# A change to a kernel

A Trainium2 kernel in Tile. Each change is traced through the code before it is run; then its result is given, and at the end why.

## The inputs

From the reference program:

~~~python
D_MODEL = 1024
BATCH = 1
SEQ = 512
DEPTH = 1
HEAD_DIM = 64
FOX_HEADS = 8
NSA_HEADS = 8
NSA_KV_GROUPS = 2
NSA_REP = NSA_HEADS // NSA_KV_GROUPS
CMP_BLOCK = 32
CMP_STRIDE = 16
CMP_HIDDEN = 256
SLC_BLOCK = 64
SLC_TOPK = 16
WINDOW = 512
Q_BLOCK = 128
REL_BUCKETS = 32
REL_MAX_DIST = 128
D_FF = 4 * D_MODEL
RMS_EPS = 1e-6
NEG_INF = -1e30
FORCED_SCORE = 1e4
SCALE = HEAD_DIM ** -0.5
FOX_W = FOX_HEADS * HEAD_DIM
NSA_W = NSA_HEADS * HEAD_DIM
KV_W = NSA_KV_GROUPS * HEAD_DIM
IN_SPLITS = (FOX_W, FOX_W, FOX_W, FOX_HEADS,
             NSA_W, KV_W, KV_W, KV_W, KV_W, KV_W, KV_W, 3 * NSA_HEADS,
             D_MODEL, D_MODEL)
IN_WIDTH = sum(IN_SPLITS)
N_META = 16
BLOCK = 128
PAD = BLOCK - N_META
WINDOW_2 = 128
A_HEADS = 8
A_KV_HEADS = 2
A_HEAD_DIM = 64
B_HEADS = 8
B_HEAD_DIM = 64
B_Q_RANK = 256
B_KV_RANK = 128
IDX_HEADS = 4
IDX_DIM = 64
TOPK_MAX = 256
N_BUCKETS = 32
MAX_DISTANCE = 128
TOTAL_HEADS = A_HEADS + B_HEADS
EPS = 1e-6
NEG = -1e30
def setup_inputs(seed=0):
    out = dict(first_inputs(seed))
    for name, value in second_inputs(seed + 1).items():
        if name != "x":
            out[name + "_2"] = value
    return out
def setup_inputs(seed=0):
    import zlib
    import numpy as np
    out = dict(_drawn_inputs(seed))
    spreads = {}
    factors = {'cmp_pe_k': 4.62,
     'b_gates_2': 8.0,
     'q_norm_g_2': 8.0,
     'kv_norm_g_2': 4.542,
     'idx_k_ln_g_2': 4.916,
     'idx_k_ln_b_2': 8.0,
     'sinks_2': 29.869,
     'rel_bias_2': 2.739,
     'ffn_norm_g_2': 3.489}
    for name, (base, spread) in spreads.items():
        noise = np.random.default_rng([zlib.crc32(name.encode()), seed]).standard_normal(out[name].shape)
        drawn = base * np.exp(spread * noise) if base else spread * noise
        out[name] = jnp.asarray(drawn.astype(out[name].dtype))
    for name, factor in factors.items():
        out[name] = (out[name] * factor).astype(out[name].dtype)
    return out
~~~

## The kernel

This version passes the check below. Parts that the changes do not touch are left out, as marked.

~~~python
from contextlib import ExitStack
import numpy as np
import concourse.bass as bass
import concourse.tile as tile
from concourse import mybir
F32 = mybir.dt.float32
F32R = mybir.dt.float32r
BF16 = mybir.dt.bfloat16
AF = mybir.ActivationFunctionType
OP = mybir.AluOpType
AX = mybir.AxisListType
PSUM = bass.MemoryType.PSUM
DRAM = bass.MemoryType.DRAM
P = 128
T = 512
D = 1024
KD = 8
# ... lines 18 to 23 stand in the diff
PTS = 384
PTW = 3 * PTS + T
F2_GROUPS = [8, 8, 6]
UKV, UQ = 6, 8
W_UB, W_ASC, W_UA = 656, 1008, 384
# ... lines 29 to 70 left out
ORDER = panel_order()
# ... lines 72 to 101 left out
    for n, src in (("brf", "w_br_fox"), ("brn", "w_br_nsa"), ("2bra", "w_branch_a_2"), ("2brb", "w_branch_b_2")):
# ... lines 103 to 147 left out
def vec_array(a):
    v = np.zeros((P, NPV), np.float32)
    def put(n, x):
# ... lines 151 to 171 left out
def shape_consts():
# ... lines 173 to 182 left out
    ident = np.eye(P, dtype=np.float32)
# ... lines 184 to 201 left out
class Core:
    def __init__(self, prog, nc):
        self.nc = nc
        self.vector, self.scalar = Engine(prog, nc.vector, "v"), Engine(prog, nc.scalar, "a")
# ... lines 206 to 212 stand in the diff
    tkp = 5, 5, 5, 0
    rsb = 0.3
    hop, rel, dl, dw = 0.23, 0.3, 1.0, 2.0
# ... lines 216 to 226 left out
        self.ev, self.open, self.end = [], {}, {}
        self.sq, self.promised = {}, set()
        self.rings, self.reads, self.left, self.seen = {}, {}, {}, set()
    def nm(self, s):
        self.cnt += 1
        return "%s_%d" % (s, self.cnt)
    def u(self, dt=F32, shape=(P, T), name="u"):
        return self.upool.tile(list(shape), dt, name=self.nm(name), tag="u", bufs=self.nu)
    def v(self, dt=F32, shape=(P, T), name="v"):
        return self.vpool.tile(list(shape), dt, name=self.nm(name), tag="v", bufs=self.nv)
    def kk(self, dt=F32):
        return self.kpool.tile([P, TK], dt, name=self.nm("kk"), tag="kk", bufs=self.nk)
    def tmp(self, dt=F32, shape=(P, T)):
# ... lines 240 to 248 left out
        return self.tpool.tile(list(shape), dt, name=self.nm("tmp"), tag="tmp", bufs=self.ntmp)
# ... lines 250 to 252 left out
    def small(self, shape, dt=F32, bufs=8):
        n = int(np.prod(shape[1:]))
        return self.cpool.tile(list(shape), dt, name=self.nm("sm"), tag="sm%d" % n, bufs=bufs)
    def ps(self, tag, steps=1):
# ... lines 257 to 261 left out
        t = self.pp.tile([P, T], F32, name=self.nm("ps" + tag), tag=tag, bufs=self.psb[tag])
# ... lines 263 to 271 left out
    def dma(self, dst, src, q=None):
# ... lines 273 to 277 left out
    def pv(self, n, k=0, w=1, rows=P):
        o = PV[n][0] + k
        return self.pvt[:rows, o:o + w]
# ... lines 281 to 283 left out
        ps = [x.tensor.name for x in aps if x.space == PSUM]
# ... lines 285 to 326 left out
        if label in self.promised:
# ... lines 328 to 331 left out
        self.ev.append(dict(t=self.time() + at, seq=self.cnt, label=label, steps=list(steps), after=after, prio=prio,
                            open=True, new=True))
# ... lines 334 to 491 left out
        def s1():
            for h, l, o in parts:
                nc.scalar.copy(h, raw[:, o:o + h.free_size()])
        def s2():
            for h, l, o in parts:
                self.lo(l, raw[:, o:o + h.free_size()], h)
# ... lines 498 to 502 left out
    def w_split_to(self, i):
        nc = self.nc
        while self.wsplit <= min(i, NPAN - 1):
            n = self.wsplit
            self.w_load_to(n)
            nm = ORDER[n]
# ... lines 509 to 513 left out
                hi = self.wpool.tile([P, 1024], F32R, name=self.nm("wh"), tag="wh", bufs=self.nwh)
                lo = self.wpool.tile([P, 1024], F32R, name=self.nm("wl"), tag="wl", bufs=self.nwh)
                def s1(hi=hi, raw=raw, w=w):
                    nc.scalar.copy(hi[:, 0:w], raw[:, 0:w])
                def s2(hi=hi, lo=lo, raw=raw, w=w, n=n):
                    e = nc.gpsimd if self.on_pool(n) else nc.vector
                    e.tensor_sub(lo[:, 0:w], raw[:, 0:w], hi[:, 0:w].bitcast(F32))
# ... lines 521 to 523 left out
    def w_get(self, name):
# ... lines 525 to 535 left out
    def hi(self, dst, src):
        self.nc.scalar.copy(dst, src)
    def lo(self, dst, src, hi):
        self.nc.vector.tensor_sub(dst, src, hi.bitcast(F32))
    def split(self, dst, src):
        self.hi(dst[0], src)
        self.lo(dst[1], src, dst[0])
    def mms(self, out, a, b, start, stop):
        self.nc.tensor.matmul(out, a, b, start=start, stop=stop, skip_group_check=True)
    def mm3(self, ps, ah, al, bh, bl, start, stop):
# ... lines 546 to 559 stand in the diff
                    self.ensure(x[2])
# ... lines 561 to 573 stand in the diff
        st = {}
        def s1():
            st["m"] = tmp()[0:rows, 0:w]
            nc.vector.tensor_scalar(st["m"], ps(), 1.0 / n, EPS, op0=OP.mult, op1=OP.add)
        def s2():
            nc.scalar.activation(out(), st["m"], AF.Ln)
            nc.scalar.activation(out(), out(), AF.Exp, scale=-0.5)
        def s3():
            m, y, a = st["m"], out(), tmp()[0:rows, 0:w]
            nc.vector.tensor_mul(a, y, y)
            nc.vector.scalar_tensor_tensor(a, a, -0.5, m, op0=OP.mult, op1=OP.mult)
            nc.vector.scalar_tensor_tensor(y, a, 1.5, y, op0=OP.add, op1=OP.mult)
# ... lines 586 to 588 left out
    def colsum(self, src, w=T):
        ps = self.ps("t")
        self.nc.tensor.matmul(ps[:, 0:w], self.ones, src, start=True, stop=True)
        return ps[:, 0:w]
    def norm(self, label, n, tiles, out, evac=None, w=T):
        self.promise(*tiles, again=True)
        st = self.sq[n] = {}
        r = {}
        def s0():
            r["ps"] = self.ps("t")[:, 0:w]
            self.nc.tensor.matmul(r["ps"], self.ones, st["sum"], start=True, stop=False)
        def s1():
            self.nc.tensor.matmul(r["ps"], self.ones, st["last"], start=False, stop=True)
        self.chain((label, "sum"), s0, after=tuple(tiles[:-1]) + (("sq", n),))
        steps = [lambda: evac(r["ps"])] if evac else self.rstd_steps(lambda: r["ps"], w, D, out=out)
        self.chain(label, s1, *steps, after=((label, "sum"), tiles[-1], ("sql", n)))
    def sq_chain(self, n, k, src, scale=None, pool=None):
        nc = self.nc
        st = self.sq[n]
# ... lines 608 to 627 left out
        def s1():
            nc.scalar.activation(dst[0], src, AF.Copy, scale=g)
        def s2():
            nc.vector.scalar_tensor_tensor(dst[1], src, g, dst[0][:].bitcast(F32), op0=OP.mult, op1=OP.subtract)
        return [s1, s2]
    def dump(self, name, src, k=None):
# ... lines 634 to 658 left out
    def scaled(self, ps, scale=None, R=None, rows=P):
        nc = self.nc
        t = self.tmp()
        R = self.R if R is None else R
# ... lines 663 to 667 left out
    def q_tile(self, label, scale, ps, put, fox=None):
        nc = self.nc
        st = {}
        def s1():
            st["t"] = self.scaled(ps, scale)
# ... lines 673 to 678 left out
        def s3():
            t = st["t"]
            res = []
            for hh in range(2):
# ... lines 683 to 686 left out
                if fox is not None:
                    qx = self.v(F32R, (68, T), name="qx")
                    self.dma(qx[0:64], qs[b:b + 64])
                    self.c_rows(label, qx, 2 * fox + hh, 2)
                res.append((qs, qx))
            put(res)
# ... lines 693 to 703 stand in the diff
                nc.tensor.transpose(pt[:, P * b:P * b + P], st["t"][:, P * b:P * b + P], self.ident)
            st["pt"] = pt[:].rearrange("p (b c) -> p b c", b=4)
        def s3():
            st["v"] = [self.v(F32R, (P, 4, P), name="vt") for _ in range(2)]
            for hh, vt in enumerate(st["v"]):
                self.hi(vt[:, :, 0:64], st["pt"][:, :, 64 * hh:64 * hh + 64])
        def s4():
# ... lines 711 to 717 stand in the diff
            self.q_tile("fq%d" % p, 0.125, ps, lambda r: self.fq.__setitem__(p, r), fox=p)
        def ev_k(j, ps):
            st = {}
            def s1():
                st["t"] = self.scaled(ps)
            def s2():
                st["k"] = [(self.v(F32R, name="ks"), self.v(F32R, (68, T), name="kl")) for _ in range(2)]
                for hh, (ks, kl) in enumerate(st["k"]):
# ... lines 726 to 739 left out
        ev, name = proj[n]
        return (name, self.dense(name, self.X, KD, ev, **k))
    def fl_evac(self, j, ps):
        nc = self.nc
        st = {}
        def s1():
            st["t"] = self.scaled(ps, rows=32)
            st["tri"] = self.v(name="tri")
            nc.scalar.dma_start(st["tri"], self.I["tri"])
# ... lines 749 to 770 left out
        def s4():
# ... lines 772 to 775 left out
        def s5():
# ... lines 777 to 789 left out
            def s1():
                st["t"] = self.scaled(ps)
# ... lines 792 to 801 left out
    def cmp_blk(self, c, kt2, out):
        nc = self.nc
        label = "blk" + c
# ... lines 805 to 815 left out
            def s2(st=st):
                st["h"] = self.v(F32R, name="blkh")
                self.hi(st["h"][:], st["f"][:])
            def s3(half=half, st=st):
                l = self.v(F32R, name="blkl")
                self.lo(l[:], st["f"][:], st["h"][:])
                out[half] = ((st["h"][:].rearrange("p (a m) -> p a m", a=8), l[:].rearrange("p (a m) -> p a m", a=8)))
            self.chain(label, s1, s2, s3, after=(c + "c",))
    def cmp_part(self, c, q, blk, acc):
        nc = self.nc
        self.ensure("blk" + c)
        wh, wl = self.w_get("w1%s%d" % (c, q))
        ps = self.ps("d")
# ... lines 829 to 841 left out
    def cmp_mlp(self, c, acc):
        nc = self.nc
        st = {}
        label = "mlp" + c
        wh, wl = self.w2[c]
# ... lines 847 to 852 left out
        def s2():
            nc.vector.tensor_mul(st["h"], st["e"], acc[c])
        def s3():
            pt = st["pt"] = self.ps("t")
            for k in range(2):
                nc.tensor.transpose(pt[:, 64 * k:64 * k + 64], st["h"][:, P * k:P * k + P], self.ident[0:64, 0:64])
# ... lines 859 to 889 left out
        self.chain(label, s1, s2, s3, f[0], f[1], f[2], after=((label, 3),))
# ... lines 891 to 894 left out
            def s1():
                st["t"] = self.scaled(ps)
            def s2():
                st["k"] = [(self.v(F32R, name="ks"), self.v(F32R, name="kl")) for _ in range(2)]
                for g, (ks, kl) in enumerate(st["k"]):
                    self.hi(ks[64 * g:64 * g + 64], st["t"][64 * g:64 * g + 64])
# ... lines 901 to 914 left out
    def gate(self, name, dst, m, mul=None, bias=None, pool=None):
# ... lines 916 to 923 left out
            def s2():
                nc.scalar.activation(st["t"], st["t"], AF.Exp, scale=-1.0, bias=0.0 if bias is None else bias)
            def s3():
                nc.scalar.activation(st["t"], st["t"], AF.Ln, bias=self.one)
# ... lines 928 to 939 left out
        return [self.apool.tile([P, PTW], F32R, name=self.nm("pt"), tag="pt%d" % x, bufs=1) for x in range(2)]
# ... lines 941 to 944 left out
                u["P"] = self.apool.tile([P, 1280], F32, name=self.nm("P"), tag="P", bufs=2)
# ... lines 946 to 953 left out
            def s3():
                nc.vector.reciprocal(l, l)
                if u.get("gate") is not None:
                    nc.vector.tensor_mul(l, l, u["gate"][:, i:i + 1])
# ... lines 958 to 965 left out
                u["pt"] = self.pt_tiles()
# ... lines 967 to 971 left out
                nc.tensor.transpose(pt[:, P * j:P * j + P], u["P"][:, o:o + P], self.ident)
# ... lines 973 to 979 left out
        hi, lo = u["pt"]
# ... lines 981 to 993 left out
    def o_done(self, h, store, label, do_split=True):
        p, hh = divmod(h, 2)
        def go(po):
            st = {}
            def s1():
                st["t"] = self.tmp()
                self.nc.scalar.copy(st["t"][0:64], po[64:128])
# ... lines 1001 to 1006 left out
            def s3():
                st["h"] = self.u(F32R, name="oh")
                self.hi(st["h"][:], self.opair[:])
# ... lines 1010 to 1013 left out
            steps = [s1, s2]
# ... lines 1015 to 1020 left out
        return tuple((label, h) for h in range(8))
# ... lines 1022 to 1024 left out
            def s1(p=p, st=st):
                st["h"] = self.u(F32R, name="oh")
                self.hi(st["h"][:], src[p][:])
            def s2(p=p, st=st):
                l = self.u(F32R, name="ol")
                self.lo(l[:], src[p][:], st["h"][:])
                dst[p] = (st["h"], l)
            self.chain(label, s1, s2)
    def cmp_bias(self):
        nc = self.nc
        self.cb = []
        for g in range(2):
# ... lines 1037 to 1040 left out
            def s0(g=g, bt=bt):
# ... lines 1042 to 1045 left out
            def s1(bt=bt, st=st):
                pb = st["p"] = self.ps("t")
                for i in range(4):
                    nc.tensor.transpose(pb[:, P * i:P * i + P], bt[:, P * i:P * i + P], self.ident)
            def s2(t=t, st=st):
                x = st["p"][:, 31:32]
                src = bass.AP(tensor=x.tensor, offset=x.offset, ap=[list(x.ap[0]), [32, 16], [-1, 32]])
                nc.scalar.copy(t[:].rearrange("p (a c) -> p a c", a=16), src)
            self.chain("cb", s0, s1, s2, after=("vad",))
    def bias_rows(self, label, oh, dst, rows, col, spans):
        nc = self.nc
        steps = []
# ... lines 1058 to 1064 left out
                    st["ps"] = ps = self.ps("s")
# ... lines 1066 to 1068 left out
                def s2(w=w, d=do + o - so, st=st):
                    nc.scalar.copy(dst[0:rows, d:d + w], st["ps"][0:rows, 0:w])
# ... lines 1071 to 1073 left out
    def cmp_unit(self, g):
# ... lines 1075 to 1077 left out
        st = {}
        label = ("pc", g)
        def s0():
            pss = st["ps"] = [self.ps("s"), self.ps("s")]
# ... lines 1082 to 1094 left out
                nc.vector.tensor_add(v[0], st["ps"][e][:, 0:256].rearrange("p (i a c) -> p i a c", i=4, a=2), v[1])
# ... lines 1096 to 1099 left out
        def s2():
            nc.scalar.activation(st["s"], st["s"], AF.Exp)
# ... lines 1102 to 1112 left out
        def s4():
            pt = st["pt"] = self.ps("t", 2)
            for i in range(4):
                nc.tensor.transpose(pt[:, P * i:P * i + P], st["s"][:, P * i:P * i + P], self.ident)
        def s5():
# ... lines 1118 to 1123 left out
        after = ("mlpk", "cb", "nq%d" % (2 * g), "nq%d" % (2 * g + 1))
        self.promise(*after)
        self.chain(label, s0, s1, s2, s3, s4, s5, s6, after=after)
    def block1_attention(self):
        nc, tc = self.nc, self.tc
        mm = nc.tensor.matmul
        with ExitStack() as c1:
            self.vpool = c1.enter_context(tc.tile_pool(name="v1", bufs=1))
            self.apool = c1.enter_context(tc.tile_pool(name="a1", bufs=1))
            self.nv = self.nv1
            self.pk = self.pk0
            self.x_load()
            tb = self.v(shape=(33, 24), name="tb")
            self.tb = [self.v(F32R, (33, 24), name="tb") for _ in range(2)]
            nc.vector.memset(tb[32:33], 1.0)
# ... lines 1139 to 1146 stand in the diff
                self.dma(t, self.I["oh"][:, T * k:T * k + T])
                oh.append(t)
            self.bias_rows("va", oh, va, 8, 0, ((0, W_UB, W_ASC),))
            self.bias_rows("v1", oh, v1, 8, 0, ((0, 0, 640),))
            self.bias_rows("v2", oh, v2, 16, 8, ((0, 0, W_UB), (W_UB, W_UB + W_ASC, W_UA)))
            self.kch = self.apool.tile([P, 64], F32R, name="kch")
            self.kcl = self.apool.tile([P, 64], F32R, name="kcl")
            self.vc = self.apool.tile([P, 2, 4, P], F32R, name="vc")
# ... lines 1155 to 1169 left out
            wh, wl = (self.v(F32R, name="w2") for _ in range(2))
# ... lines 1171 to 1207 left out
                    def s1():
                        ga[2 * m + j] = self.u(name="mga")
                        nc.scalar.copy(ga[2 * m + j], ps)
# ... lines 1211 to 1271 left out
            def s1():
                st["t"] = self.tmp()
                nc.vector.tensor_mul(st["t"], gb[k], ps)
                nc.vector.tensor_add(st["t"], st["t"], ga[k])
            def s2():
                st["h"] = self.u(F32R, name="mgh")
                self.hi(st["h"][:], st["t"][:])
            def s3():
                l = self.u(F32R, name="mgl")
                self.lo(l[:], st["t"][:], st["h"][:])
                self.merged[k] = (st["h"], l, ("mg", k))
            self.chain(("mg", k), s1, s2, s3, after=labels(k))
        yield from self.dense(name, x, 4, ev, sub=2)
# ... lines 1285 to 1298 left out
    def ffn1(self, x, after, last):
        nc = self.nc
        acc, hid = {}, {}
        def ev_a(n):
            def ev(j, ps):
                st = {}
                def s1():
                    st["r"] = self.tmp()
                    nc.scalar.activation(st["r"], ps, AF.Relu)
                def s2():
                    nc.vector.tensor_mul(st["r"], st["r"], st["r"])
                def s3():
                    st["h"] = self.v(F32R, name="hh")
                    self.hi(st["h"][:], st["r"][:])
                def s4():
# ... lines 1314 to 1318 left out
        def ev_b(m, g):
            def ev(j, ps):
                def s0():
                    acc[m] = self.v(name="acc")
                    nc.scalar.copy(acc[m], ps)
                def s1():
                    nc.vector.tensor_add(acc[m], acc[m], ps)
                def s2(src=None):
                    nc.vector.tensor_mul(acc[m], acc[m] if src is None else src, self.R2)
                    nc.vector.tensor_add(x[m], x[m], acc[m])
                steps, after_l = [[s0], [s1], [s1, s2], [lambda: s2(ps)] + (after(m) if g == 3 else [])][g], (("acc", m, g - 1),)
# ... lines 1330 to 1336 left out
        for g in range(4):
            self.stream([("a", self.dense("fa%d" % (8 * g + i), self.Xk, KD, ev_a(8 * g + i))) for i in range(8)])
            self.finish()
            if g == 0:
                self.chain("R2", lambda: nc.vector.tensor_mul(self.R2, self.R, self.R), after=("R",))
            if g == 3:
                last()
            self.stream([("b", self.dense("fb%d_%d" % (m, g), hx(g), 8, ev_b(m, g))) for m in range(8)])
            self.finish()
    def w_out(self, pre, x, after):
        nc = self.nc
        def ev(m):
            def go(j, ps):
                self.chain(("X", m), lambda: nc.vector.tensor_add(x[m], x[m], ps), *after(m))
# ... lines 1351 to 1358 stand in the diff
            for n, scale in sts:
                self.sq_chain(n, m, src, scale)
        return [a, b, sq]
    def x_load(self):
# ... lines 1363 to 1372 left out
        self.R = self.rkeep.tile([P, T], F32, name="Ra", tag="R", bufs=2)
        self.norm("R", 0, self.xl, lambda: self.R[:])
        for k in range(8):
            self.chain(("X", k), *self.x_steps(self.XD, k, x[k], self.pv("g_attn", k), [(0, None)], self.u),
                       at=3.0 + 1.0 * k)
    def dense_pair(self, names, evacs, Ms):
# ... lines 1379 to 1382 left out
        for j in range(KD + self.lag):
            for i, k in enumerate((j, j - self.lag)):
                if 0 <= k < KD:
                    self.ensure(("w", n + i))
                    x = self.Xk(k)
                    wh, wl = self.whl[n + i]
# ... lines 1389 to 1396 left out
    def block1(self):
        nc, tc = self.nc, self.tc
        self.XD, self.X, self.merged = {}, self.Xk, {}
        self.xl = tuple(("X", k) for k in range(8))
        self.block1_attention()
        with ExitStack() as c:
            self.vpool = c.enter_context(tc.tile_pool(name="vf1", bufs=1))
            self.pk = self.pk2
            self.nv = self.nvf
# ... lines 1406 to 1410 left out
            self.XD = {}
            self.R = self.rkeep.tile([P, T], F32, name="Rb", tag="R", bufs=2)
# ... lines 1413 to 1427 stand in the diff
                           after=("pb", "R1"))
            def s2():
                t = st["t"] = self.tmp()
                nc.vector.tensor_mul(t, N["R1"], N["R1"])
                nc.vector.tensor_mul(t, t, N["R"])
            def s3():
                nc.vector.tensor_mul(N["R"], N["R"], N["R1"])
            def resid(m):
                nc.vector.scalar_tensor_tensor(x[m], x[m], self.pv("g_final", m), N["R1"], op0=OP.mult, op1=OP.mult)
# ... lines 1437 to 1500 stand in the diff
                st["r"] = self.small([P, 5])
            def s4():
                nc.vector.tensor_tensor(st["k3"], st["k3"], st["r"][:].unsqueeze(2).to_broadcast([P, 5, 64]),
                                        op=OP.mult)
            def s5():
                k3 = st["k3"]
                p1, p2 = st["p"] = self.ps("t"), self.ps("t")
                for b in range(4):
                    nc.tensor.transpose(p1[0:64, P * b:P * b + P], k3[:, b], self.ident)
                nc.tensor.transpose(p2[0:64, 0:NMETA], k3[0:NMETA, 4], self.ident[0:NMETA, 0:NMETA])
            def s6():
                p1, p2 = st["p"]
                f = st["f"] = self.kk()
                g, b = self.pv("lng", rows=64), self.pv("lnb", rows=64)
                nc.vector.tensor_scalar(f[0:64, 0:NMETA], p2[0:64, 0:NMETA], g, b, op0=OP.mult, op1=OP.add)
                nc.vector.tensor_scalar(f[0:64, NMETA:TK], p1[0:64], g, b, op0=OP.mult, op1=OP.add)
            def s7():
                self.stack_k("ik", st["f"], 0, self.ik)
            self.chain("ik", s1, s2, s3,
# ... lines 1520 to 1526 stand in the diff
        st = {}
        def s1():
            st["k"] = ks, kl = self.kk(F32R), self.kk(F32R)
            self.hi(ks[b:b + 64], f[b:b + 64])
        def s2():
            ks, kl = st["k"]
            self.lo(kl[b:b + 64], f[b:b + 64], ks[b:b + 64])
            self.dma(ks[o:o + 64], ks[b:b + 64])
# ... lines 1535 to 1574 stand in the diff
            def s4():
                st["sq"], st["r"] = self.kk(), self.kk()
                nc.scalar.activation(st["sq"], st["f"], AF.Square)
            def s5():
                rs["a"] = self.colsum(st["sq"][:, 0:T], T)
                rs["b"] = self.colsum(st["sq"][:, T:TK], NMETA)
            def s6():
                nc.vector.scalar_tensor_tensor(st["f"], st["f"], self.pv("kvn"), st["r"], op0=OP.mult, op1=OP.mult)
            def s7():
                h = st["h"] = self.kk(F32R)
                self.hi(h[:], st["f"][:])
                f = st["f"]
                pt = st["pt"] = self.ps("t")
                for b in range(4):
                    nc.tensor.transpose(pt[:, P * b:P * b + P], f[:, NMETA + P * b:NMETA + P * b + P], self.ident)
                p2 = st["p2"] = self.ps("t")
                nc.tensor.transpose(p2[0:NMETA, 0:P], f[:, 0:NMETA], self.ident)
            def s8():
                l = self.kk(F32R)
                self.lo(l[:], st["f"][:], st["h"][:])
                self.ckT = (st["h"], l)
                h, l = self.mpool.tile([P, 4, P], F32R, name="ckh"), self.mpool.tile([P, 4, P], F32R, name="ckl")
# ... lines 1597 to 1607 stand in the diff
            st = {}
            dst = (self.v(F32R, name="bqh"), self.v(F32R, name="bql"))
            self.bq[k] = (dst[0], dst[1], ("bq", k))
            def s1():
                st["t"] = self.scaled(ps)
            def s2():
                nc.scalar.activation(dst[0], st["t"], AF.Copy, scale=self.pv("qn", k))
                s = st["s"] = self.v(name="bsq")
                nc.scalar.activation(s, st["t"], AF.Square)
            def s3():
                nc.vector.scalar_tensor_tensor(dst[1], st["t"], self.pv("qn", k), dst[0][:].bitcast(F32),
# ... lines 1619 to 1624 left out
            def s4():
# ... lines 1626 to 1635 left out
            def s1():
                st["t"] = self.scaled(ps, 0.125, self.Rq)
            def s2():
                st["h"] = self.u(F32R, name="qh")
                self.hi(st["h"][:], st["t"][:])
            def s3():
                l = self.u(F32R, name="ql")
                self.lo(l[:], st["t"][:], st["h"][:])
                self.qq[m] = (st["h"], l)
# ... lines 1645 to 1651 left out
        src = raw[:, T:2 * T].rearrange("p (h d) -> p h d", h=8)
# ... lines 1653 to 1675 left out
                def s1(ps=ps, n=n, st=st):
                    st["r"] = self.tmp()
                    nc.scalar.activation(st["r"][:, 0:n], ps[:, 0:n], AF.Relu)
# ... lines 1679 to 1700 left out
    def topk(self, i):
# ... lines 1702 to 1714 left out
        steps = [one] * 16 + [last] if i else [one] * 2 + [last_low]
        self.chain(("tk", i), *steps, after=(("sc", i), ("tk", i - 1)), prio=self.tkp[i])
    AOFF = [0, 144, 400, 656]
    def unA_S(self, c):
        def go(u):
# ... lines 1720 to 1724 left out
                u["P"] = self.apool.tile([P, 1344], F32, name=self.nm("P"), tag="P", bufs=2)
# ... lines 1726 to 1728 left out
            nm, l, Pt = u["m"], u["l"], u["P"]
# ... lines 1730 to 1742 left out
                def s1(d=d, w=w, p=p, i=i):
                    self.softmax_piece(d, self.back(wa[:, 0:w]), p, nm[:, i:i + 1], self.nsink[:, h:h + 1])
                def s2(p=p, i=i):
                    self.exp_piece(p, nm[:, i:i + 1], l[:, i:i + 1])
# ... lines 1747 to 1749 left out
                def s3():
                    nc.scalar.activation(es, nm, AF.Exp, bias=self.pv("sink", h))
# ... lines 1752 to 1766 left out
                u["pt"] = [t[:, 0:1024].rearrange("p (j q) -> p j q", j=4) for t in self.pt_tiles()]
# ... lines 1768 to 1785 left out
                def s1():
                    self.hi(h, src)
                    self.hi(mh[0:NMETA, 0:P], ms)
                def s2():
                    self.lo(l, src, h)
                    self.lo(ml[0:NMETA, 0:P], ms, mh[0:NMETA, 0:P])
# ... lines 1792 to 1798 left out
        hi, lo = u["pt"]
        mh, ml = self.amt
# ... lines 1801 to 1816 left out
        ps = self.ps("d", 2)
        self.mm3(ps, self.uk[0][b:b + 64, s], self.uk[1][b:b + 64, s], qh[b:b + 64], ql[b:b + 64], True, True)
        hi, lo = self.v(F32R, name="qah"), self.v(F32R, name="qal")
# ... lines 1820 to 1824 left out
    def unB_S(self, i):
        def go(u):
# ... lines 1827 to 1830 left out
                u["P"] = self.apool.tile([P, 1344], F32, name=self.nm("P"), tag="P", bufs=2)
                u["m"], u["l"] = self.small([P, 5]), self.small([P, 4])
            nm, l, Pt = u["m"], u["l"], u["P"]
# ... lines 1834 to 1849 left out
                def s1(c=c, d=d, bo=bo, m=m, mo=mo):
                    self.softmax_piece(d, self.back(u["w"][:, TK - bo - m:TK - bo]), Pt[:, mo:mo + m], nm[:, i + c:i + c + 1],
                                       3e38 if c == 0 else nm[:, i:i + 1])
# ... lines 1853 to 1855 left out
            def s2():
                self.exp_piece(p, nm[:, i + n - 1:i + n], l[:, i:i + 1])
            def s3():
                nc.vector.reciprocal(l[:, i:i + 1], l[:, i:i + 1])
# ... lines 1860 to 1866 left out
                u["pt"] = self.pt_tiles()
# ... lines 1868 to 1888 left out
        hi, lo = u["pt"]
# ... lines 1890 to 1902 left out
        ps = self.ps("d", 2)
# ... lines 1904 to 1910 left out
    def block2_attention(self):
        nc, tc = self.nc, self.tc
        with ExitStack() as c:
            self.vpool = c.enter_context(tc.tile_pool(name="v2", bufs=1))
            self.apool = c.enter_context(tc.tile_pool(name="a2", bufs=1))
            self.kpool = c.enter_context(tc.tile_pool(name="k2", bufs=1))
            self.mpool = c.enter_context(tc.tile_pool(name="m2", bufs=1))
# ... lines 1918 to 1920 left out
            self.nbg = self.mpool.tile([P, 16], F32, name="nbg")
            nc.vector.tensor_scalar_mul(self.nbg, self.pv("bga", 0, 16), -1.0)
            self.iw = self.mpool.tile([P, 4, 4], F32, name="iw")
            self.avm = self.mpool.tile([P, 2, P], F32R, name="avm")
            self.amt = (self.mpool.tile([P, T], F32R, name="amth"), self.mpool.tile([P, T], F32R, name="amtl"))
            self.cm = tuple(self.mpool.tile([P, P], F32R, name="cm" + x) for x in "hl")
            for x in (self.avm,) + self.amt + self.cm:
                nc.gpsimd.memset(x[:].bitcast(F32), 0.0)
            self.mk = self.mpool.tile([P, 1344], BF16, name="mk")
            self.sct = self.mpool.tile([P, 1344], F32, name="sct")
            self.identb = self.mpool.tile([P, P], BF16, name="identb")
# ... lines 1932 to 1938 stand in the diff
                def ev(j, ps):
                    k = 2 * m + j
                    self.chain(("bra", k), lambda: nc.vector.tensor_mul(ga[k], ga[k], ps), after=("2ga%d" % k,))
                yield from self.dense("2bra%d" % m, [oa[k] for k in range(4)], 4, ev, sub=2)
            def gate(c, m, dst):
                k = m + (8 if c == "b" else 0)
                n = "2g%s%d" % (c, m)
                return (n, self.gate(n, dst, m, bias=self.nbg[:, k:k + 1], pool=self.v if k > 13 else self.u))
# ... lines 1947 to 1984 left out
    def ffn2(self, x, after, last):
# ... lines 1986 to 1989 left out
                def s1():
                    gt[n] = self.v(name="gt")
                    nc.vector.tensor_mul(gt[n], ps, self.R)
                def s2():
                    nc.scalar.activation(gt[n], gt[n], AF.Silu)
# ... lines 1995 to 1999 left out
                def s1():
                    nc.vector.tensor_mul(gt[n], gt[n], ps)
                def s2():
                    st["h"] = self.v(F32R, name="hh")
                    self.hi(st["h"][:], gt[n][:])
# ... lines 2005 to 2010 left out
        def ev_d(m, g):
            def ev(j, ps):
                def s0():
                    acc[m] = self.v(name="acc")
                    nc.scalar.copy(acc[m], ps)
                def s1():
                    nc.vector.tensor_add(acc[m], acc[m], ps)
                def s2():
                    nc.vector.tensor_mul(acc[m], acc[m], self.R)
                    nc.vector.tensor_add(x[m], x[m], acc[m])
# ... lines 2021 to 2034 left out
            def s2():
                nc.vector.tensor_mul(acc[m][:, cs], ps, self.R[:, cs])
                nc.vector.tensor_add(x[m][:, cs], x[m][:, cs], acc[m][:, cs])
# ... lines 2038 to 2061 left out
    def block2(self):
        nc, tc = self.nc, self.tc
        self.block2_attention()
        with ExitStack() as c:
# ... lines 2066 to 2076 left out
            N, H = {}, T // 2
# ... lines 2078 to 2080 left out
                def s1():
                    nc.vector.tensor_mul(t[:, 0:H], x[m][:, cs], N["R"][:, cs])
                    nc.vector.tensor_mul(t[:, H:T], x[m + 1][:, cs], N["R"][:, cs])
                def s2():
                    nc.sync.dma_start(self.out[P * m:P * m + 2 * P, cs].rearrange("(j p) c -> p j c", j=2),
                                      t[:].rearrange("p (j c) -> p j c", j=2))
                self.chain("out", s1, s2, after=(("Rd", hb), ("xg", m, hb), ("xg", m + 1, hb)))
            def norms():
                R = N["R"] = self.rkeep.tile([P, T], F32, name="Rd", tag="R", bufs=2)
# ... lines 2090 to 2104 left out
    def build(self):
        nc, tc, ctx = self.nc, self.tc, self.ctx
        self.cpool = ctx.enter_context(tc.tile_pool(name="const", bufs=1))
        self.rkeep = ctx.enter_context(tc.tile_pool(name="rkeep", bufs=1))
# ... lines 2109 to 2112 left out
        self.pp = ctx.enter_context(tc.tile_pool(name="ps", bufs=1, space=PSUM))
# ... lines 2114 to 2117 left out
        self.cst, self.mw, self.ident = cst, cst[:, 0:T], cst[:, T:T + P]
        self.ones = self.cpool.tile([P, P], F32, name="ones")
# ... lines 2120 to 2166 left out
~~~

## The check

Each version is built for the chip and then run in the instruction-level simulator with its race detector on. The run must end, and the outputs must be finite and agree with the reference within bounds. A version can fail by a data race, a semaphore race, a deadlock, NaN or inf, wrong values, a read of memory that it has not written, or a refusal by the build. The simulator fills memory that was never written with NaN and refuses most reads of bytes that still belong to an earlier tile. Tile gives a tile its slot at its first write; tiles of one tag take their slots in the order in which the code first writes them, while other ready work may be reordered; a deadlock over slots is found when the kernel is built.

## Change 1, to the kernel above

~~~diff
--- before.py
+++ after.py
@@ -18,6 +18,7 @@
 DH = 64
 NMETA = 16
 TK = T + NMETA
+HT = TK // 2
 NEG = -1e30
 EPS = 1e-6
 NF2 = 22
@@ -206,7 +207,7 @@
         self.gpsimd, self.tensor = Engine(prog, nc.gpsimd, "p"), Engine(prog, nc.tensor, "t")
         self.sync = Engine(prog, nc.sync, "s")
 class Prog:
-    nu, nv1, nv2, nvf, nk = 34, 25, 10, 42, 7
+    nu, nv1, nv2, nvf, nk = 34, 25, 10, 41, 7
     nwr, nwh, ntmp, la = 3, 3, 4, 3
     psb = {"d": 3, "s": 2, "t": 2, "o": 1}
     early = 0.7
@@ -546,14 +547,13 @@
         self.mms(ps, ah, bh, start, False)
         self.mms(ps, ah, bl, False, False)
         self.mms(ps, al, bh, False, stop)
-    def dense(self, name, X, nk, evac, M=P, sub=1, meta=False, steps=1, tag="d"):
+    def dense(self, name, X, nk, evac, M=P, sub=1, steps=1, tag="d"):
         whl = None
         for j in range(sub):
             if whl is None:
                 whl = self.w_get(name)
             wh, wl = whl
             ps = self.ps(tag, steps)
-            pm = self.ps("s") if meta else None
             for k in range(nk):
                 x = X[k] if not callable(X) else X(k)
                 if len(x) > 2:
@@ -561,13 +561,29 @@
                 o = (j * nk + k) * M
                 a, b = wh[:, o:o + M], wl[:, o:o + M]
                 self.mm3(ps[0:M], a, b, x[0], x[1], k == 0, k == nk - 1)
-                if meta:
-                    self.mm3(pm[0:NMETA, 0:M], self.mh[:, k], self.ml[:, k], a, b, k == 0, k == nk - 1)
                 yield
-            if meta:
-                evac(j, ps, pm)
-            else:
-                evac(j, ps)
+            evac(j, ps)
+    def dense_meta(self, name, evac, M=P, tag="d"):
+        wh, wl = self.w_get(name)
+        ps = self.ps(tag), self.ps("s")
+        for k in range(KD):
+            self.X(k)
+            xh, xl = self.XM[k]
+            a, b = wh[:, k * M:k * M + M], wl[:, k * M:k * M + M]
+            for n, (w, x) in enumerate(((a, xh), (a, xl), (b, xh))):
+                for e in range(2):
+                    self.mms(ps[e][0:M, 0:HT], w, x[:, HT * e:HT * e + HT], k == 0 and n == 0, k == KD - 1 and n == 2)
+            yield
+        evac(ps)
+    def scaled_meta(self, dst, ps, rows=P, M=NMETA):
+        nc = self.nc
+        R, w = self.Rf, HT - M
+        nc.vector.tensor_mul(dst[0:rows, 0:w], ps[0][0:rows, M:HT], R[0:rows, M:HT])
+        nc.vector.tensor_mul(dst[0:rows, w:w + HT], ps[1][0:rows, 0:HT], R[0:rows, HT:TK])
+        if M:
+            m = self.small([P, M])
+            nc.vector.tensor_mul(m[0:rows], ps[0][0:rows, 0:M], R[0:rows, 0:M])
+            return m
     def rstd_steps(self, ps, w, n, rows=P, out=None, tmp=None):
         nc = self.nc
         tmp = tmp or self.tmp
@@ -693,11 +709,15 @@
         self.chain(label, s1, s2, s3, after=("R",))
     def c_rows(self, label, t, h, r):
         self.chain(label, lambda: self.dma(t[64:68], self.cscr[h, r:r + 4]), after=("fl",))
-    def v_tile(self, label, ps, put):
+    def v_tile(self, label, ps, put, meta=None):
         nc = self.nc
         st = {}
         def s1():
-            st["t"] = self.scaled(ps)
+            if meta is None:
+                st["t"] = self.scaled(ps)
+            else:
+                st["t"] = self.tmp()
+                st["m"] = self.scaled_meta(st["t"], ps)
         def s2():
             pt = self.ps("t", 2)
             for b in range(4):
@@ -711,7 +731,14 @@
             for hh, vt in enumerate(st["v"]):
                 self.lo(vt[:, :, 64:128], st["pt"][:, :, 64 * hh:64 * hh + 64], vt[:, :, 0:64])
             put(st["v"])
-        self.chain(label, s1, s2, s3, s4, after=("R",))
+        def m1():
+            st["pm"] = self.ps("t")
+            nc.tensor.transpose(st["pm"][0:NMETA, 0:P], st["m"], self.ident)
+        def m2():
+            src = st["pm"][0:NMETA, 0:P].rearrange("p (g d) -> p g d", g=2)
+            self.split((meta[0:NMETA, :, 0:64], meta[0:NMETA, :, 64:128]), src)
+        self.chain(label, s1, s2, s3, s4, *([] if meta is None else [m1, m2]),
+                   after=("R",) if meta is None else ("R", "meta"))
     def fox_proj(self, p):
         nc = self.nc
         def ev_q(j, ps):
@@ -1139,8 +1166,8 @@
             nc.sync.dma_start(tb[0:32], self.I["tbl"])
             self.chain("tb", lambda: self.hi(self.tb[0][:], tb[:]), lambda: self.lo(self.tb[1][:], tb[:], self.tb[0][:]),
                        at=18.0, prio=4)
-            v1 = self.apool.tile([8, 640], F32, name="v1")
             va, v2 = (self.apool.tile([P, PTW], F32, name="row", tag="pt%d" % x, bufs=1) for x in range(2))
+            v1 = va[0:8, W_ASC:W_ASC + 640]
             oh = []
             for k in range(4):
                 t = self.v(F32R, shape=(33, T), name="oh")
@@ -1351,8 +1378,16 @@
             return go
         self.stream([("wo", self.dense(pre + "%d" % m, self.merged_x, 8, ev(m))) for m in range(8)])
         self.finish()
-    def x_steps(self, X, m, src, g, sts, pool):
-        hi, lo = pool(F32R, name="xh"), pool(F32R, name="xl")
+    def x_steps(self, X, m, src, g, sts, pool, meta=False):
+        if meta:
+            hi, lo = self.XM[m] = pool(F32R, (P, TK), name="xh"), pool(F32R, (P, TK), name="xl")
+            def c():
+                self.hi(hi[:, 0:NMETA], self.mt[:, m])
+                self.nc.gpsimd.tensor_sub(lo[:, 0:NMETA], self.mt[:, m], hi[:, 0:NMETA].bitcast(F32))
+            self.chain(("xm", m), c, after=("mt",), prio=3)
+            hi, lo = hi[:, NMETA:TK], lo[:, NMETA:TK]
+        else:
+            hi, lo = pool(F32R, name="xh"), pool(F32R, name="xl")
         X[m] = (hi, lo)
         a, b = self.xg((hi, lo), src, g)
         def sq():
@@ -1413,15 +1448,17 @@
             self.R2 = self.v(name="R2")
             self.norm("R", 0, self.xl, lambda: self.R[:])
             self.w_out("wo", x, lambda m: self.x_steps(self.XD, m, x[m], self.pv("g_mlp", m), [(0, None)], self.v))
-            X2 = {}
-            gg = self.v(shape=(P, 8), name="gg")
+            X2, self.XM = {}, {}
+            gg = self.small([P, 8])
             nc.vector.tensor_mul(gg, self.pv("g_final", 0, 8), self.pv("g2", 0, 8))
             x2 = tuple(("x", k) for k in range(8))
             N = {}
             st = {}
             def norms():
                 N["R1"] = self.rkeep.tile([P, T], F32, name="R1", tag="R", bufs=2)
-                N["R"] = self.rkeep.tile([P, T], F32, name="Rt", tag="R", bufs=2)
+                self.Rf = self.rkeep.tile([P, TK], F32, name="Rt", tag="R", bufs=2)
+                N["R"] = self.Rf[:, NMETA:TK]
+                self.meta_prep(self.Rf)
                 self.norm("R1", 0, x2, lambda: N["R1"][:])
                 self.norm("pb", 1, x2, None, evac=lambda ps: nc.scalar.copy(N["R"], ps))
                 self.chain("Rt", s2, *self.rstd_steps(lambda: st["t"][:], T, D, out=lambda: N["R"][:]), s3,
@@ -1437,64 +1474,57 @@
                 nc.sync.dma_start(self.xscr[m], x[m])
                 self.dump("x1", x[m][:], m)
             self.ffn1(x, lambda m: self.x_steps(X2, m, x[m], gg[:, m:m + 1],
-                                                [(0, None), (1, self.pv("g_final", m))], self.u), norms)
+                                                [(0, None), (1, self.pv("g_final", m))], self.u, True), norms)
             self.ensure(*x2)
             self.R = N["R"]
             self.chain("R", lambda: None, after=("Rt",))
             for m in range(8):
                 self.chain("resid", lambda m=m: resid(m), after=("R1",), prio=7)
-            self.X = lambda k: (self.ensure(("x", k)), X2[k])[1]
-    def meta_prep(self):
-        nc = self.nc
-        mt = self.v(shape=(P, 8, NMETA))
+            self.X = lambda k: (self.ensure(("x", k), ("xm", k)), X2[k])[1]
+    def meta_prep(self, R):
+        nc = self.nc
+        mt, self.mt = self.v(shape=(P, 8, NMETA), name="mt"), self.v(shape=(P, 8, NMETA), name="mt")
         nc.sync.dma_start(mt, self.I["metaT"])
-        self.mh = self.mpool.tile([P, 8, NMETA], F32R, name="mh")
-        self.ml = self.mpool.tile([P, 8, NMETA], F32R, name="ml")
-        t = self.v(shape=(P, 8, NMETA))
-        self.rm = self.mpool.tile([P, 1], F32, name="rm")
         st = {}
         def s0():
-            nc.vector.tensor_tensor(t, mt, self.pv("g2", 0, 8).unsqueeze(2).to_broadcast([P, 8, NMETA]), op=OP.mult)
-        def s0a():
-            self.hi(self.mh[:], t[:])
+            nc.vector.tensor_tensor(self.mt, mt, self.pv("g2", 0, 8).unsqueeze(2).to_broadcast([P, 8, NMETA]),
+                                    op=OP.mult)
             nc.scalar.activation(mt, mt, AF.Square)
-        def s0b():
-            self.lo(self.ml[:], t[:], self.mh[:])
         def s1():
             st["ps"] = ps = self.ps("t")
             for k in range(8):
-                nc.tensor.matmul(ps[0:NMETA, 0:2], mt[:, k], self.ones[:, 0:2], start=(k == 0), stop=(k == 7))
-        self.chain("meta", s0, s0a, s0b, s1,
-                   *self.rstd_steps(lambda: st["ps"][0:NMETA, 0:1], 1, D, rows=NMETA,
-                                    out=lambda: self.rm[0:NMETA], tmp=lambda: self.small([P, 1])), at=8.0)
-    def mT(self):
-        return self.mpool.tile([P, P], F32, name=self.nm("mT"), tag="mT", bufs=2)
+                nc.tensor.matmul(ps[:, 0:NMETA], self.ones, mt[:, k], start=(k == 0), stop=(k == 7))
+        self.chain("mt", s0, at=4.0)
+        self.chain("meta", s1, *self.rstd_steps(lambda: st["ps"][:, 0:NMETA], NMETA, D, out=lambda: R[:, 0:NMETA],
+                                                tmp=lambda: self.small([P, NMETA])), after=("mt",))
     def idx_k(self):
-        def ev(j, ps, pm):
+        def ev(ps):
             nc = self.nc
             st = {}
             def s1():
-                st["t"] = self.scaled(ps, rows=68)
+                st["t"] = self.tmp()
+                st["m"] = self.scaled_meta(st["t"], ps, rows=68)
                 k = st["k"] = self.tmp()
                 k3 = st["k3"] = k[:, 0:320].rearrange("p (b c) -> p b c", b=5)
                 nc.gpsimd.memset(k3[:, 4], 0.0)
-                nc.vector.tensor_scalar_mul(k3[0:NMETA, 4], pm[0:NMETA, 0:64], self.rm[0:NMETA])
             def s2():
                 pt = self.ps("t")
                 for b in range(4):
                     nc.tensor.transpose(pt[:, 68 * b:68 * b + 68], st["t"][0:68, P * b:P * b + P],
                                         self.ident[0:68, 0:68])
+                nc.tensor.transpose(pt[0:NMETA, 272:336], st["m"][0:64], self.ident[0:64, 0:64])
+                st["zm"] = pt[0:NMETA, 272:336]
                 st["z"] = pt[:, 0:272].rearrange("p (b c) -> p b c", b=4)
             def s3():
                 k3, z = st["k3"], st["z"]
                 nc.vector.tensor_copy(k3[:, 0:4], z[:, :, 0:64])
+                nc.vector.tensor_copy(k3[0:NMETA, 4], st["zm"])
                 nc.vector.tensor_scalar_mul(self.iw, z[:, :, 64:68], 0.0625)
                 s = self.small([P, 5])
                 nc.vector.tensor_reduce(s, k3, axis=AX.X, op=OP.add)
                 nc.vector.tensor_scalar_mul(s, s, 1.0 / 64)
                 nc.vector.tensor_tensor(k3, k3, s[:].unsqueeze(2).to_broadcast([P, 5, 64]), op=OP.subtract)
-                q = self.tmp()
-                q3 = q[:, 0:320].rearrange("p (b c) -> p b c", b=5)
+                q3 = st["t"][:, 0:320].rearrange("p (b c) -> p b c", b=5)
                 nc.vector.tensor_mul(q3, k3, k3)
                 v = st["v"] = self.small([P, 5])
                 nc.vector.tensor_reduce(v, q3, axis=AX.X, op=OP.add)
@@ -1520,7 +1550,7 @@
                        *self.rstd_steps(lambda: st["v"][:], 5, 64, out=lambda: st["r"][:],
                                         tmp=lambda: self.small([P, 5])), s4, s5, s6, s7,
                        after=("R", "meta"))
-        yield from self.dense("2ik", self.X, KD, ev, M=68, meta=True, tag="o")
+        yield from self.dense_meta("2ik", ev, M=68, tag="o")
     def stack_k(self, label, f, b, dst):
         nc = self.nc
         o = 64 - b
@@ -1535,40 +1565,23 @@
             self.dma(kl[o:o + 64], kl[b:b + 64])
             dst[b // 64] = (ks, kl)
         self.chain(label, s1, s2)
-    def meta_cols(self, st, ps, pm):
-        nc = self.nc
+    def meta_cols(self, st, ps):
         def s1():
-            f = st["f"] = self.kk()
-            nc.vector.tensor_mul(f[:, NMETA:TK], ps, self.R)
-            t = st["mt"] = self.mT()
-            nc.vector.tensor_scalar_mul(t[0:NMETA], pm[0:NMETA, 0:P], self.rm[0:NMETA])
-        def s2():
-            pt = st["pt"] = self.ps("t")
-            nc.tensor.transpose(pt[:, 0:NMETA], st["mt"][0:NMETA], self.ident[0:NMETA, 0:NMETA])
-        def s3():
-            nc.vector.tensor_copy(st["f"][:, 0:NMETA], st["pt"][:, 0:NMETA])
-        return [s1, s2, s3]
+            st["f"] = self.kk()
+            self.scaled_meta(st["f"], ps, M=0)
+        return [s1]
     def a_k(self):
-        def ev(j, ps, pm):
+        def ev(ps):
             st = {}
             def s4():
                 for g in range(2):
                     self.stack_k("ak", st["f"], 64 * g, self.ak)
-            self.chain("ak", *self.meta_cols(st, ps, pm), s4, after=("R", "meta"))
-        yield from self.dense("2ak", self.X, KD, ev, meta=True)
+            self.chain("ak", *self.meta_cols(st, ps), s4, after=("R", "meta"))
+        yield from self.dense_meta("2ak", ev)
     def a_v(self):
-        def ev(j, ps, pm):
-            nc = self.nc
-            self.v_tile("av", ps, self.av.extend)
-            def s1():
-                t = self.mT()
-                nc.vector.tensor_scalar_mul(t[0:NMETA], pm[0:NMETA, 0:P], self.rm[0:NMETA])
-                src = t[0:NMETA].rearrange("p (g d) -> p g d", g=2)
-                self.split((self.avm[0:NMETA, :, 0:64], self.avm[0:NMETA, :, 64:128]), src)
-            self.chain("av", s1, after=("meta",))
-        yield from self.dense("2av", self.X, KD, ev, meta=True)
+        yield from self.dense_meta("2av", lambda ps: self.v_tile("av", ps, self.av.extend, meta=self.avm))
     def b_kv(self):
-        def ev(j, ps, pm):
+        def ev(ps):
             nc = self.nc
             st = {}
             rs = {}
@@ -1597,11 +1610,11 @@
                 self.split((h[:], l[:]), st["pt"][:].rearrange("p (b c) -> p b c", b=4))
                 self.ck = (h, l)
                 self.split((self.cm[0][0:NMETA], self.cm[1][0:NMETA]), st["p2"][0:NMETA, 0:P])
-            self.chain("bkv", *self.meta_cols(st, ps, pm), s4, s5,
+            self.chain("bkv", *self.meta_cols(st, ps), s4, s5,
                        *self.rstd_steps(lambda: rs["a"], T, P, out=lambda: st["r"][:, 0:T]),
                        *self.rstd_steps(lambda: rs["b"], NMETA, P, out=lambda: st["r"][:, T:TK]),
                        s6, s7, s8, after=("R", "meta"))
-        yield from self.dense("2bkv", self.X, KD, ev, meta=True)
+        yield from self.dense_meta("2bkv", ev)
     def b_q(self, k):
         def ev(j, ps):
             nc = self.nc
@@ -1932,7 +1945,6 @@
             nc.vector.tensor_copy(self.identb, self.ident)
             self.nsink = self.mpool.tile([P, 8], F32, name="nsink")
             nc.vector.tensor_scalar_mul(self.nsink, self.pv("sink", 0, 8), -1.0)
-            self.meta_prep()
             oa, oaf, ob, ga, gb = {}, {}, {}, {}, {}
             def bra(m):
                 self.ensure("oa")
~~~

### Trace

1. Hunks in order.
- `HT = TK // 2` = 264.
- `nvf` goes from 42 to 41 (tag "v" of pool vf1).
- `dense` loses its meta path. `dense_meta` takes one bank of `tag` and one of "s" and moves 264 columns into each. `scaled_meta` evacuates both banks.
- `v_tile` gains `meta`, with steps m1 and m2 (tag "t", tag sm16, `avm`).
- `v1` becomes columns 1008..1648 of `va` (tag pt0).
- `x_steps` gains `meta`: tiles [128, 528] in tag "u", with columns 0..15 written by chain ("xm", m).
- `gg` moves to `small`. Rt becomes `self.Rf` [128, 528] in tag "R". `meta_prep` moves from block 2 into `norms` and takes two "v" tiles.
- `idx_k`, `a_k`, `a_v`, `b_kv` and `meta_cols` use the new path. The tiles mh, ml, rm and mT go away.

2. Do the bounds of `dense_meta` hold? `x[:, HT*e:HT*e+HT]` gives 0..264 and 264..528 of a 528-wide tile. Each output is 264 fp32 = 1056 bytes, inside one 2 KiB bank. At k=0, n=0 both e=0 and e=1 carry start. Each e has its own tile from its own tag, hence its own bank, so one start cannot clear the other's bits. At k=7, n=2 both stop. A middle trip (k=3) has six matmuls and no flag. The three products are a·xh, a·xl and b·xh, which are the same three as `mm3(a, b, xh, xl)`. Closed.

3. Is every column read by those matmuls written first? Columns 16..527 come from `a, b = self.xg((hi, lo), src, g)` with hi and lo re-bound to `hi[:, NMETA:TK]`. Columns 0..15 come from `c`: a ScalarE copy, then a gpsimd subtract, all in SBUF, which GpSimd may access. `self.X(k)` ensures ("x", k) and ("xm", k) before `self.XM[k]` is used. `self.XM[m] = pool(...), pool(...)` in the chained assignment stores the full-width pair, since the slices are bound afterwards. Closed.

4. `self.mt` is written in s0 of "mt", and `c` has after=("mt",). `norms` runs as `last()` before the g=3 "b" stream, and ("xm", m) is registered inside the evacuation of that stream, so the name `self.mt` exists by then. s0 reads mt on VectorE and then squares it in place on ScalarE; Tile orders that write after the read. The meta tile holds metaT·g2, as the removed t did. Closed.

5. Meta statistics: `matmul(ps[:, 0:NMETA], self.ones, mt[:, k])` over k=0..7 sums squares over partitions and chunks, and every one of the 128 output partitions gets the sum per meta column. `rstd_steps` with w=16, rows=128, n=D writes R[:, 0:16]. Its tmp is `small([P, 16])`, sliced 0:128, 0:16. The value that was a per-partition scalar of the transposed form is now a row factor, which matches outputs laid out as [M, token]. Closed.

6. `scaled_meta`, M=16: w=248. dst 0..248 takes ps[0] columns 16..264 times R 16..264. dst 248..512 takes ps[1] 0..264 times R 264..528. m takes ps[0] 0..16 times R 0..16. With M=0: w=264, dst 0..264 and 264..528, which fills the `kk` tile of TK columns with meta first, the layout of the old `f[:, NMETA:TK]`. Each multiply has one PSUM input. The chains carry after=("R", "meta") in ik, ak, av and bkv, so both parts of Rf are written. Closed.

7. `R` slots: two buffers. Now the meta chain may write Rf before R1 is written. Does a third live tile hold a slot? Ra served the attention, Rb feeds `R2` through `tensor_mul(self.R2, self.R, self.R)` at g=0, and ffn1 then multiplies by R2 alone. At g=3 both are dead in the printed lines, leaving two slots for two tiles. `N["R"]` is now a slice; `N["R"][:]`, `scalar.copy(N["R"], ps)` and the in-place multiplies accept an access pattern of 512 columns. Closed.

8. `idx_k`: m has rows 0..67 and `st["m"][0:64]` is transposed with a 64×64 identity into pt[0:16, 272:336]. The four body transposes take 0..272, so 336 of 512 columns are used and nothing overlaps. All are transposes with nothing accumulating across them, so bit clearing does no harm. k3[0:16, 4] is copied after the gpsimd memset of k3[:, 4]; rows 16..127 stay 0. Reusing `st["t"]` for q3 writes 320 columns on all 128 partitions before v reads them, and the only earlier readers are the PE transposes, which Tile orders. The `z` and `zm` values live in PSUM, not in t. Closed.

9. `v_tile` with meta: m1 transposes [128, 16] to [16, 128] with the full identity. m2 splits it as [16, 2, 64] into avm, zeroed by the memset in block2_attention. The hi copy reads PSUM on ScalarE, the lo subtract on VectorE reads one PSUM input plus an SBUF one. m1's bank is taken after s4, the last use of pt. Closed.

10. `v1` in va: va fills 0..1008 by span (0, W_UB, W_ASC); v1 fills 1008..1648, under PTW = 1664, partitions 0..7. They do not overlap. v1 is now tied to the pt0 slot, so its readers must come before the first `pt_tiles` write; those lines are left out. v2 sits under the same kind of tag and its `bias_rows` call comes after v1's. No printed line shows a late reader.

11. Slots of vf1: XD 16, hid 16, acc 8 and R2 make 41, and gg was the 42nd. The new 41 agrees. The two mt tiles come at g=3 after the last "a" stream, where the 16 XD tiles have had their last read. Closed, on the printed tiles.

12. Is `self.mt` read after vf1 closes? It is a "v" tile of vf1. block1 ends with `self.ensure(*x2)`, which names ("x", k) and not ("xm", k), while `self.X` ensures ("xm", k) only in block 2. If an ("xm", m) event were still open there, its copy would read a tile of a closed pool. "mt" has at=4.0 while the g=3 stream holds 8·8·3 = 192 matmuls, so it is ready early. ("xm", 7) is registered before ("X", 7)'s counterpart chain ("x", 7), has one ready step, and is followed by `self.finish()` and the ensure. The bodies of finish and of the event picker are left out. This spot has no printed closing line, and no printed line shows the event left open either.

13. Space: "u" grows by 34·64 = 2176 bytes, "R" by 128, and sm16 by up to 512, perhaps with 256 for sm8. Against it stand 2560 for v1, 2048 for one v slot, and about 2050 for mh, ml and the mT pair. Each phase nets a few hundred bytes to about 1 KiB. The total cannot be formed from the printed lines.

14. Weighing: the arithmetic, layout, bank use, slot counts and orderings close. The riskiest access is the read of `self.mt` by ("xm", m) near the end of vf1. The line nearest to closing it is `self.finish()` after the g=3 "b" stream, with `self.ensure(*x2)` behind it. Space is the next risk. Nothing printed leads to a certain fault, so the forecast is a pass.

Verdict before the run: it passes the check (chance of passing: 71 in 100).

### Result

The version read memory that it had not written, or went out of bounds.

~~~text
RuntimeError: Attempt to read data for sbuf tensor xh_1793_6687 (id: 919) accessed memory that's potentially conflicting with
  - ol_942_3145 (line 235, 
~~~

## Trying a fix

The read tensor is `xh_1793_6687` (id 919). The older owner is `ol_942_3145`, to which line 235 belongs: the `upool.tile` line of `u`, one lower after `HT`. The rest is cut. Both are tag "u" tiles. In `x_steps` with `meta`, the nested `c` looks up `hi` and `lo` when its chain runs, after `hi, lo = hi[:, NMETA:TK], lo[:, NMETA:TK]` has rebound them. Its `0:NMETA` then means tile columns 16..31: `c` overwrites body columns, and columns 0..15 stay unwritten. The likely reader is `dense_meta`, whose e = 0 matmul takes columns 0..263 from `self.XM`; bytes 0..63 still belong to `ol`. The change set this off. `c` must keep the full-width pair, so default arguments bind it before the rebinding. No other printed closure of the change has its tile names rebound.

~~~diff
--- before.py
+++ after.py
@@ -1382,5 +1382,5 @@
         if meta:
             hi, lo = self.XM[m] = pool(F32R, (P, TK), name="xh"), pool(F32R, (P, TK), name="xl")
-            def c():
+            def c(hi=hi, lo=lo):
                 self.hi(hi[:, 0:NMETA], self.mt[:, m])
                 self.nc.gpsimd.tensor_sub(lo[:, 0:NMETA], self.mt[:, m], hi[:, 0:NMETA].bitcast(F32))
~~~

The defaults hold the 528-wide tiles, so `c` writes columns 0..15 of both, `xg` writes 16..527, and the two ranges no longer overlap. No tile, slot or byte of space is added, and the build was already passed. What remains is what the first fault could hide: values in the new meta path, or a late ("xm", m) reading `self.mt` after vf1 closes. Both seem less likely than a pass. Chance of passing: 84 in 100.

The patched version passed the check.

The run confirms the late binding: with `hi` and `lo` bound at definition, the read is accepted and the outputs agree with the reference, in the simulator only, as the patched version was not run on a chip. The patch cures the fault and gives up nothing of the change or its overlap. The run does not name the instruction that read first, and it shows no late read of `self.mt`. The fix section said that `c` overwrites body columns. By the code it writes columns 16..31, but whether its values stay there depends on whether it runs before or after the steps `a` and `b` from `xg`, an order that the printed lines do not settle. The unwritten columns 0..15 are the fault either way.

## Why change 1 failed

The rule that decides is Python's closure rule, read from the code: a nested function looks up a captured name when it runs, while a default argument is evaluated at its definition. The simulator's refusal of an earlier tile's bytes made the fault visible.

By the code a chip would multiply stale data into the meta columns, so it would be harmed too (not run). The kernel before the change wrote its own tiles, with `self.hi(self.mh[:], t[:])` and the matching `lo`, and rebound none of those names.

The trace in hindsight. Step 3 went wrong, and step 1 had already stated the same thing in its hunk list, "with columns 0..15 written by chain ("xm", m)". Step 3 said "Columns 0..15 come from `c`" and closed because "the slices are bound afterwards". That reasoning holds for `self.XM[m]`, which stores objects. It was never applied to `c`, which looks up names. The step itself noted that hi and lo are re-bound, and step 4 noted that `c` waits for "mt", so both halves of the fault were on the page. Elsewhere the kernel guards closures with defaults, as in `def s1(hi=hi, raw=raw, w=w)`, a further printed hint.

Step 12 raised the lifetime of `self.mt`, and step 14 ranked it as riskiest, which was the wrong place. Its claims that layout closes and that "Nothing printed leads to a certain fault" were false, since the printed lines of `x_steps` hold the fault. The message names an `xh` tile, so it does not support that suspicion, and the patched version passes with those lines unchanged. The sums in steps 2, 6 and 11 recount correctly.

To carry over. When a deferred step is a Python closure and its enclosing function rebinds a captured name between the closure's definition and its run, evaluate the step's slices with the binding in force when it runs and check which columns of the full tile are then left unwritten.
